# A change to a kernel

A Trainium2 kernel in raw Bass. Each change is traced through the code before it is run; then its result is given, and at the end why.

## The inputs

From the reference program:

~~~python
D_MODEL = 1024
BATCH = 1
SEQ = 256
DEPTH = 1
ROPE_THETA = 500000.0
EPS = 1e-6
Q_BLOCK = 128
A_HEADS = 8
A_KV_HEADS = 2
A_HEAD_DIM = 64
A_ROT_DIM = A_HEAD_DIM // 4
IDX_HEADS = 8
IDX_DIM = 64
IDX_ROT_DIM = IDX_DIM // 4
INDEX_TOPK_MAX = 256
B_HEADS = 8
B_Q_RANK = 256
B_KV_RANK = 128
B_NOPE_DIM = 64
B_ROPE_DIM = 32
B_V_DIM = 64
D_FF = 2816
CONV_WIDTH = 3
A_Q_W = A_HEADS * A_HEAD_DIM
A_KV_W = A_KV_HEADS * A_HEAD_DIM
IDX_Q_W = IDX_HEADS * IDX_DIM
B_OUT_W = B_HEADS * B_V_DIM
IN_SPLITS = [A_Q_W, A_KV_W, A_KV_W, IDX_Q_W, IDX_DIM, IDX_HEADS,
             B_Q_RANK, B_KV_RANK, B_ROPE_DIM, D_MODEL, D_MODEL]
IN_PROJ_W = int(sum(IN_SPLITS))
IN_OFFSETS = [int(o) for o in np.cumsum(IN_SPLITS)[:-1]]
DEPTH_2 = 2
N_MIXERS = 2
N_A_LAYERS = (DEPTH_2 + 1) // 2
N_B_LAYERS = DEPTH_2 // 2
HGRN_EXPAND = 128
HGRN_HEADS = D_MODEL // HGRN_EXPAND
HGRN_FDIM = HGRN_HEADS * HGRN_EXPAND
HGRN_IDIM = D_MODEL // HGRN_HEADS
HGRN_CHUNK = 64
ATTN_HEADS = 8
def setup_inputs(seed=0):
    out = dict(first_inputs(seed))
    for name, value in second_inputs(seed + 1).items():
        if name != "x":
            out[name + "_2"] = value
    return out
def setup_inputs(seed=0):
    import zlib
    import numpy as np
    out = dict(_drawn_inputs(seed))
    spreads = {}
    factors = {'idx_k_norm_g': 3.418,
     'q_a_norm_g': 8.0,
     'kv_a_norm_g': 8.0,
     'norm_ffn_g': 3.147,
     'conv_b': 5.811,
     'norm_mix_2': 3.91,
     'norm_ffn_2': 3.038,
     'hgrn_lb_logits_2': 6.549,
     'hgrn_out_norm_2': 4.887,
     'final_norm_2': 2.829}
    for name, (base, spread) in spreads.items():
        noise = np.random.default_rng([zlib.crc32(name.encode()), seed]).standard_normal(out[name].shape)
        drawn = base * np.exp(spread * noise) if base else spread * noise
        out[name] = __import__('jax').numpy.asarray(drawn.astype(out[name].dtype))
    for name, factor in factors.items():
        out[name] = (out[name] * factor).astype(out[name].dtype)
    return out
~~~

## The kernel

This version passes the check below. Parts that the changes do not touch are left out, as marked.

~~~python
import math
from contextlib import ExitStack
import concourse.bass as bass
import numpy as np
from concourse import mybir
F32 = mybir.dt.float32
F32R = mybir.dt.float32r
I32 = mybir.dt.int32
ALU = mybir.AluOpType
ACT = mybir.ActivationFunctionType
AX_X = mybir.AxisListType.X
P = 128
S = 256
TT = S // P
# ... lines 15 to 18 left out
HEADS = 8
# ... lines 20 to 26 left out
BIAS_LEN = 384
# ... lines 28 to 36 left out
FAR = 1.0e30
UNSEEN = 2.0 ** 100
# ... lines 39 to 44 stand in the diff
    c = np.zeros((P, K_END), np.float32)
    c[:, K_ID:K_ID + P] = np.eye(P)
    dist = S - 1 - np.arange(BIAS_LEN)
# ... lines 48 to 51 left out
    for j in range(BIAS_LEN):
# ... lines 53 to 134 left out
def build(nc, a, out):
    granules, G = plan_granules()
    RING = 3
    GW = 2048
    QK = (2, 3, 4, 5, 6, 7, 8, 9)
    ahead2 = {16: (8,), 17: (9,), 18: (10,), 19: (11,), 20: (12,), 21: (13, 14), 22: (15,)}
    with ExitStack() as ctx:
        def sb(name, shape, dt=F32):
            return ctx.enter_context(nc.sbuf_tensor(name, shape, dt))
        raw = sb("raw", [P, RING, GW])
        w_hi = sb("w_hi", [P, RING, GW], F32R)
        w_lo = sb("w_lo", [P, RING, GW], F32R)
        x_both = sb("x_both", [P, DC, 2, S], F32R)
        x_hi, x_lo = x_both[:, :, 0, :], x_both[:, :, 1, :]
# ... lines 149 to 154 left out
        vcol = sb("vcol", [P, 3, 88])
        stat = sb("stat", [P, 196])
        ident_r = sb("ident_r", [P, P], F32R)
        unseen = sb("unseen", [P, 2, TT, S], F32R)
# ... lines 159 to 165 stand in the diff
            v = work[0:parts, start:start + n]
            names = "abcd"[:len(dims)]
# ... lines 168 to 172 left out
        qi_T = region(7632, HEADS, S, parts=HD)
        qb_T = region(7632, HEADS, S, parts=BQ)
        qa_T = region(9680, HEADS, S, parts=HD)
        kb_T = region(11728, HEADS, S, parts=BQ)
# ... lines 177 to 180 left out
        v_b = region(16592, TT, 512)
# ... lines 182 to 190 left out
        bias_row = xn[0:HEADS, 1, 0:BIAS_LEN]
# ... lines 192 to 210 left out
        km_T = region(2048, HEADS, S)
        v_m = region(4096, TT, D)
        bias = region(6144, HEADS, S)
# ... lines 214 to 231 left out
        ssq_half, var_half = stat[:, 160:178], stat[:, 178:196]
        trig = sb("trig", [P, 2, TT, 24])
# ... lines 234 to 240 stand in the diff
            row_ready half_turned half_hi half_lo grow_in last_gate og_part og_scaled f_half f_sum q_half q_sum
            proj_copied gate_copied ssq6_ready var6_ready rstd6_ready c_scaled idx_ready qk_ready kr_ready
            group_done group_copied uq_part dots_done relu_done relu_used qb_copied qb_ready kv_copied
# ... lines 244 to 250 left out
        raw_in = [ctx.enter_context(nc.semaphore(f"raw_in{i}")) for i in range(RING)]
        x_in = [ctx.enter_context(nc.semaphore(f"x_in{i}")) for i in range(TT)]
        block = ctx.enter_context(nc.Block())
        def granule_views(n):
            name, layer, k0, kc, c0, cols = granules[n]
            dst = raw[:, n % RING, 0:kc * cols].rearrange("p (c n) -> p c n", c=kc)
            return dst, cols
# ... lines 258 to 278 left out
        def _(sp):
            def load(n, i=None, step=None):
                name, layer, k0, kc, c0, cols = granules[n]
# ... lines 282 to 293 left out
                if n >= RING:
                    sp.wait_ge(s["lo_ready"], more + (n - RING + 1))
                sp.dma_start(dst, src).then_inc(raw_in[n % RING], 16)
# ... lines 297 to 307 left out
            dst, cols = granule_views(0)
            c0 = granules[0][4]
            sp.dma_start(dst[:, 0:2, :], first[:, 0:2, c0:c0 + cols]).then_inc(s["first_in"], 16)
            sp.dma_start(dst[:, 2:4, :], first[:, 2:4, c0:c0 + cols]).then_inc(raw_in[0], 16)
# ... lines 312 to 314 left out
            for j in range(3):
                sp.dma_start(vrow[44 * (j % 2):44 * (j % 2) + 44, 1 + j // 2, :], taps[j]).then_inc(s["taps_in"], 16)
            sp.dma_start(vrow[44:88, 2, :], a["conv_b"][0].rearrange("(c p) -> c p", p=P)).then_inc(s["taps_in"], 16)
# ... lines 318 to 328 left out
            sp.dma_start(out[0, 0:P, :], h[:, 0, :]).then_inc(s["out_done"], 16)
            sp.wait_ge(s["out_b"], 2)
            sp.dma_start(out[0, P:S, 512:D], h[:, 1, 512:D]).then_inc(s["out_done"], 16)
            sp.wait_ge(s["out_done"], 48)
        @block.gpsimd
        def _(pool):
# ... lines 335 to 339 left out
            pool.dma_start(pos_i[:, :], a["positions"][0].rearrange("(t p) -> p t", p=P), allow_slow_non_contiguous=True).then_inc(s["pos_in"], 16)
            pool.dma_start(table[0:NBUCKET, :], a["rel_bias_table_2"]).then_inc(s["table_in"], 16)
# ... lines 342 to 347 left out
            pool.wait_ge(s["hi_ready"], 1)
            pool.dma_start(const[:, K_BUCKET:K_END], a["const"][:, K_BUCKET:K_END]).then_inc(s["shapes_in"], 16)
            pool.dma_start(posrow_i, a["positions"][0].partition_broadcast(P)).then_inc(s["posrow_in"], 16)
            pool.dma_start(g_ik, a["idx_k_norm_g"][0].partition_broadcast(P)).then_inc(s["gain_in"], 16)
# ... lines 352 to 374 left out
            pool.dma_start(g_final[:, :], a["norm_final_g"].partition_broadcast(P)).then_inc(s["final_in"], 16)
# ... lines 376 to 382 left out
            for t in range(TT):
                power(var[:, 6 + t:7 + t], rstd[:, 6 + t:7 + t], s["var_ready"], 6 + 2 * t, s["rstd_ready"])
                if t == 0:
                    n = G["hf"]
                    pool.wait_ge(s["row_ready"], step(3, 0, 1))
                    pool.wait_ge(s["hi_ready"], n + 1)
                    pool.wait_ge(s["lo_ready"], n)
                    pool.tensor_tensor(w_lo[:, n % RING, :], raw[:, n % RING, :], f32(w_hi[:, n % RING, :]), ALU.subtract).then_inc(s["lo_ready"], 1)
            for t in range(TT):
                power(var[:, 4 + t:5 + t], rstd[:, 4 + t:5 + t], s["var_ready"], 8, s["rstd_ready"])
            for t in range(TT):
# ... lines 394 to 396 left out
                pool.tensor_tensor(h[:, t, :], scaled[:, t, :], rstd[:, 4 + t:5 + t].broadcast_to((P, D)), ALU.mult).then_inc(s["h_final"], 1)
# ... lines 398 to 402 left out
            pool.wait_ge(s["og_scaled"], 3)
            gain(5, a["norm_ffn_2"][0])
# ... lines 405 to 410 stand in the diff
            for m in range(7, 9):
                inverse_rms(m)
        @block.scalar
        def _(act):
            then = Chain(act, s["act_step"])
            def hi(n, i=None):
                more, turns = (0, 0) if i is None else (6 * i, 32 * i)
                _, _, _, kc, _, cols = granules[n]
                act.wait_ge(raw_in[n % RING], turns + 16 * (n // RING + 1))
                if n >= RING:
                    act.wait_ge(s["products_done"], more + (n - RING + 1))
                act.activation(w_hi[:, n % RING, 0:kc * cols], raw[:, n % RING, 0:kc * cols], ACT.Copy).then_inc(s["hi_ready"], 1)
# ... lines 423 to 425 left out
            def first_operand_hi(c0, c1):
                for c in range(c0, c1):
                    if c % 2 == 0:
                        act.wait_ge(s["xt_done"], c // 2 + 1)
                    act.activation(x_hi[:, c, :], ps[:, c // 2, 256 * (c % 2):256 * (c % 2) + 256], ACT.Copy,
                                   scale=vcol[:, 0, V_MIX1 + c:V_MIX1 + c + 1]).then_inc(s["xhi_ready"], 1)
            def operand_hi(k, t, half, scale=1.0):
                act.wait_ge(s["half_turned"], step(k, t, half))
                act.activation(x_hi[:, 4 * half:4 * half + 4, P * t:P * t + P],
                               ps[:, turned(k, t, half), :].rearrange("p (a b) -> p a b", a=4), ACT.Copy, scale=scale).then_inc(s["half_hi"], 1)
# ... lines 436 to 442 left out
            def units(first, count, scale, psum_scores, copy_o, extra):
                def exps(u):
                    act.wait_ge(s["neg_ready"], u + 1)
                    for j in range(2):
                        src, dst = psum_scores(u, j)
                        ins = act.activation(dst, src, ACT.Exp, scale=scale(u),
                                             bias=neg_max[:, 2 * (u % 2) + j:2 * (u % 2) + j + 1],
# ... lines 450 to 457 left out
                for u in range(first, first + count):
# ... lines 459 to 464 left out
                    act.activation(dst, ps[:, u % 2, 0:n], ACT.Copy).then_inc(s["probT_copied"], 1)
# ... lines 466 to 474 left out
            act.dma_start(const[:, K_ID:K_ID + P], a["const"][:, K_ID:K_ID + P]).then_inc(s["const_in"], 16)
            act.dma_start(vrow[V_MIX1:V_MIX1 + 8, 0, :], a["norm_mix_g"].rearrange("l (c p) -> (l c) p", p=P)).then_inc(s["mix_in"], 16)
            for r, name in ((V_LB, "hgrn_lb_logits_2"), (V_CQ, "q_a_norm_g"), (V_CKV, "kv_a_norm_g")):
                v = a[name]
                v = v.rearrange("l (c p) -> (l c) p", p=P)
                act.dma_start(vrow[r:r + v.shape[0], 0, :], v).then_inc(s["small_in"], 16)
            act.wait_ge(s["vrow_T"], 1)
# ... lines 482 to 488 stand in the diff
            act.wait_ge(raw_in[0], 16)
            act.activation(w_hi[:, 0, first_cols:2 * first_cols], raw[:, 0, first_cols:2 * first_cols], ACT.Copy).then_inc(s["hi_ready"], 1)
            first_operand_hi(4, 8)
# ... lines 492 to 495 left out
            def copy_proj(b):
                c0, c1 = IN_BLOCKS[b]
                act.wait_ge(s["products_done"], 2 * b + 2)
                bank = 4 + 2 * (b % 2)
                act.wait_ge(s["rstd_ready"], 2)
                for t in range(TT):
                    ins = act.activation(proj[:, t, c0:c1], ps[:, bank + t, 0:c1 - c0], ACT.Copy, scale=rstd[:, t:t + 1])
                ins.then_inc(s["proj_copied"], 1)
            def copy_gate(b, last, bank):
                act.wait_ge(s["products_done"], last + 1)
                act.wait_ge(s["gate_scale"], 1)
# ... lines 507 to 509 left out
            def group(n, dst, src):
                act.wait_ge(s["group_done"], n + 1)
                act.activation(dst, src, ACT.Copy).then_inc(s["group_copied"], 1)
# ... lines 513 to 522 left out
            act.activation(ident_r[:, :], ident, ACT.Copy).then_inc(s["ident_ready"], 1)
# ... lines 524 to 533 left out
            for i, (c0, n) in ((1, (C_CQ, 256)), (2, (C_CKV, P))):
                for t in range(TT):
                    ins = act.activation(proj[:, t, c0:c0 + n], proj[:, t, c0:c0 + n], ACT.Copy, scale=rstd6[:, 2 * i + t:2 * i + t + 1])
            ins.then_inc(s["c_scaled"], 1)
            act.wait_ge(s["taps_T"], 1)
            act.activation(vcol[:, 1:3, :].rearrange("p g n -> p (g n)"), ps[:, 3, 0:176], ACT.Copy)
# ... lines 540 to 547 stand in the diff
                act.wait_ge(s["group_done"], 1 + c // 2)
                act.activation(hid_hi[:, c, :], ps[:, GROUP_BANKS[c // 2], 256 * (c % 2):256 * (c % 2) + 256], ACT.Copy,
                               scale=vcol[:, 0, V_CQ + c:V_CQ + c + 1]).then_inc(s["hhi_ready"], 1)
# ... lines 551 to 554 left out
            group(7, kb_T[HD:BQ, :, :], ps[HD:BQ, GROUP_BANKS[7], 0:S].unsqueeze(1).broadcast_to((BQ - HD, HEADS, S)))
# ... lines 556 to 562 left out
            act.wait_ge(s["products_done"], G["uk"] + 1)
            for bank in range(2):
# ... lines 565 to 576 stand in the diff
                group(8 + j, qb_T[:, 2 * j:2 * j + 2, :].rearrange("p a b -> p (a b)"), ps[0:BQ, GROUP_BANKS[8 + j], :])
            group(12, ka_T.rearrange("p a b -> p (a b)"), ps[0:HD, GROUP_BANKS[12], :])
# ... lines 579 to 582 left out
            def copy_o1(u):
                t, j = u % 2, (u % 8) // 2
                dst = (hid_hi if u < 8 else o_T if u < 12 else x_hi)[:, j, P * t:P * t + P]
# ... lines 586 to 591 stand in the diff
                if u < 2:
                    hi(g0 + 1 + u)
# ... lines 594 to 597 left out
                if u == 12:
                    act.wait_ge(s["o_copied"], 12)
                    act.activation(x_hi[:, 0:2, :], o_T[:, 0:2, :], ACT.Copy).then_inc(s["ohi_ready"], 1)
# ... lines 601 to 628 left out
            def ffn(n0, f):
                def take(p, half, n, i=None):
                    act.wait_ge(s["products_done"], (n + 1) if i is None else 6 * i + (n + 1))
                    src = early if (p, half) == (1, 0) else ps[:, 2 * half:2 * half + 2, :]
                    act.activation(up[:, p % 2, 2 * half:2 * half + 2, :], src[:, :, S:2 * S],
                                   ACT.Copy).then_inc(s["up_half"], 1)
                def conv_start(p, half, i=None):
                    par = p % 2
                    first = 2 * (PAIRS * f + p) + half + 1
                    act.wait_ge(s["up_taken"], first if i is None else 4 * i + first)
                    for ft in (2 * half, 2 * half + 1):
# ... lines 640 to 643 left out
                        act.activation(conv[:, par, ft, :], up[:, par, ft, :], ACT.Identity, scale=last, bias=bias_c).then_inc(s["conv_first"], 1)
                def silu(p, i=None):
                    par = p % 2
                    P0 = PAIRS * f + p
                    if f == 0:
                        if p == PAIRS - 1:
                            act.wait_ge(s["last_gate"], 1)
                        else:
                            act.wait_ge(s["conv_done"], P0 + 1 if i is None else 2 * i + (P0 + 1))
                        src = conv[:, par, 0:2, :]
                    else:
                        act.wait_ge(s["up_taken"], 2 * P0 + 1 if i is None else 4 * i + (2 * P0 + 1))
                        src = up[:, par, 0:2, :]
                    act.activation(act_g[:, par, :], src.rearrange("p a b -> p (a b)"), ACT.Silu).then_inc(s["gated"], 1)
                def post_hi(p, i=None):
                    par = p % 2
                    P0 = PAIRS * f + p
                    act.wait_ge(s["hid_ready"], P0 + 1 if i is None else 2 * i + (P0 + 1))
                    if p == PAIRS - 1:
                        act.wait_ge(s["products_done"], n0 + 31)
                    act.activation(hid_hi[:, 2 * par:2 * par + 2, :].rearrange("p a b -> p (a b)"), hid[:, par, :],
                                   ACT.Copy).then_inc(s["hhi_ready"], 1)
# ... lines 666 to 733 left out
            act.dma_start(g_final[:, :], a["final_norm_2"].partition_broadcast(P)).then_inc(s["final2_in"], 16)
            act.dma_start(masks, a["pair_masks"]).then_inc(s["masks_in"], 16)
            for j in range(4):
                act.wait_ge(s["products_done"], nf + j + 1)
                act.activation(K[:, 2 * j:2 * j + 2, :], fq_sums(j)[:, :, S:2 * S], ACT.Copy).then_inc(s["f_half"], 1)
# ... lines 739 to 741 left out
            for j in range(4):
                act.wait_ge(s["products_done"], nf + 5 + j)
                act.activation(Q[:, 2 * j:2 * j + 2, :], fq_sums(4 + j)[:, :, S:2 * S], ACT.Copy).then_inc(s["q_half"], 1)
# ... lines 745 to 749 left out
            def copy_block(b):
                bank = 4 + 2 * (b % 2)
                act.wait_ge(s["products_done"], nf + 8 + 2 * b + 2)
                c = 512 * (b % 2)
                dst = (inp if b < 2 else ogate)[:, :, c:c + 512]
                act.activation(dst, ps[:, bank:bank + 2, :], ACT.Copy if b < 2 else ACT.Sigmoid).then_inc(
                    s["inp_copied"] if b < 2 else s["og_copied"], 1)
            def copy_gate_tile(t):
                act.wait_ge(s["og_part"] if t == 0 else s["products_done"], 1 if t == 0 else nf + 16)
# ... lines 759 to 766 left out
            def copy_corner(level, s0, n):
                act.wait_ge(s["pairs_done"], level + 1)
# ... lines 769 to 771 left out
            nh = nf + 8
# ... lines 773 to 786 left out
            act.activation(pairs_x, ps[:, 4:6, :].rearrange("p a (b c) -> p (a b) c", c=P), ACT.Copy).then_inc(s["cross_copied"], 1)
# ... lines 788 to 794 left out
            hi(nh + 9)
# ... lines 796 to 799 left out
            hi(nh + 10)
            operand_hi(4, 1, 0)
            operand_hi(4, 1, 1)
            hi(nh + 11)
# ... lines 804 to 812 stand in the diff
                act.wait_ge(s["products_done"], n + 1)
                dst = (km_T if i % 2 else qm_T)[:, 2 * (i // 2):2 * (i // 2) + 2, :].rearrange("p a b -> p (a b)")
                act.activation(dst, ps[:, 6 + i % 2, :], ACT.Copy, scale=1.0 if i % 2 else MOBA_SCALE).then_inc(s["mqk_copied"], 1)
            def copy_v(b):
                if b == 0:
                    act.wait_ge(s["products_done"], nm + 2)
                    act.activation(v_m[:, :, 0:512], ps[:, 0:2, :], ACT.Copy).then_inc(s["mv_copied"], 1)
                    return
                for t in range(TT):
                    act.wait_ge(s["mv_part"] if t == 0 else s["products_done"], 1 if t == 0 else nm + 12)
                    act.activation(v_m[:, t, 512:D], ps[:, 6 + t, :], ACT.Copy).then_inc(s["mv_copied"], 1)
# ... lines 824 to 826 left out
            def first_exps(u):
                act.wait_ge(s["neg_ready"], u + 1)
                for j in range(2):
                    src, dst = scores2(u, j)
                    ins = act.activation(dst, src, ACT.Exp, scale=1.0, bias=neg_max[:, j:j + 1], accum_out=row_sum[:, j:j + 1])
                ins.then_inc(s["exp_done"], 1)
            def copy_o2(u):
                t, j = (u - 16) % 2, (u - 16) // 2
                dst = (hid_hi if j < 2 else x_hi)[:, 2 * j:2 * j + 2, P * t:P * t + P]
                act.activation(dst,
                               ps[:, 4 + u % 2, 0:256].rearrange("p (a b) -> p a b", a=2), ACT.Copy).then_inc(s["mo_hi"], 1)
# ... lines 838 to 858 left out
            def scale_half(t):
                act.wait_ge(s["rstd_ready"], 17 + t)
                act.wait_ge(s["half_scaled"], t + 1)
                act.activation(h[:, t, 0:512], scaled[:, t, 0:512], ACT.Copy, scale=rstd[:, 16 + t:17 + t]).then_inc(s["out_a"], 1)
# ... lines 863 to 871 left out
            act.dma_start(out[0, P:S, 0:512], h[:, 1, 0:512]).then_inc(s["out_done"], 16)
        @block.vector
        def _(dve):
            then = Chain(dve, s["dve_step"])
            def lo(n, i=None):
                _, _, _, kc, _, cols = granules[n]
                sl = slice(0, kc * cols)
                dve.wait_ge(s["hi_ready"], (n + 1) if i is None else 6 * i + (n + 1))
                dve.tensor_tensor(w_lo[:, n % RING, sl], raw[:, n % RING, sl], f32(w_hi[:, n % RING, sl]), ALU.subtract).then_inc(s["lo_ready"], 1)
            def lo_of(*ns):
                for n in ns:
# ... lines 883 to 889 stand in the diff
            def operand_lo(k, t, half, scale=1.0):
                dve.wait_ge(s["half_hi"], step(k, t, half))
                at = (slice(None), slice(4 * half, 4 * half + 4), slice(P * t, P * t + P))
                dve.scalar_tensor_tensor(x_lo[at], ps[:, turned(k, t, half), :].rearrange("p (a b) -> p a b", a=4), scale,
                                         f32(x_hi[at]), ALU.mult, ALU.subtract).then_inc(s["half_lo"], 1)
# ... lines 895 to 916 left out
            def add_columns(n0, bank):
                dve.wait_ge(s["products_done"], n0 + 2)
# ... lines 919 to 933 left out
            def out_adds(n0, parts, bank):
                def adds(t):
                    dve.wait_ge(s["part_done"] if t == 0 else s["products_done"], parts if t == 0 else n0 + 4)
                    add(t, 1, bank + t)
                return adds
            def down_ready(n_last, parts, t, c):
# ... lines 940 to 943 left out
                else:
                    dve.wait_ge(s["products_done"], n_last + 1)
# ... lines 946 to 954 left out
            def first_lo(half, ready):
# ... lines 956 to 961 stand in the diff
            first_operand_lo(4, 8)
# ... lines 963 to 967 left out
            dve.tensor_scalar(half_rstd, rstd[:, 0:2], 0.5, None, ALU.mult).then_inc(s["gate_scale"], 1)
# ... lines 969 to 972 left out
            dve.tensor_scalar(w_idx.rearrange("p (t h) -> p t h", t=TT), proj[:, :, C_IW:C_IW + HEADS], HEADS ** -0.5, None, ALU.mult)
            dve.wait_ge(s["pos_in"], 16)
            dve.wait_ge(s["warmed"], 1)
            then(dve.tensor_copy(pos_col, pos_i[:, :]))
            dve.wait_ge(s["shapes_in"], 16)
# ... lines 978 to 1001 left out
            dve.wait_ge(s["gain_in"], 16)
# ... lines 1003 to 1006 left out
            dve.wait_ge(s["posrow_in"], 16)
# ... lines 1008 to 1077 left out
            rotate(proj[:, :, C_QB:C_QB + 768], HEADS, BQ, HD, 16, 8, pool_tmp).then_inc(s["qb_ready"], 1)
            g0 = G["gate"]
# ... lines 1080 to 1086 stand in the diff
                c = 2 * (u % 2)
                n = S if u < 16 or u % 2 == 1 else P
                src = ps[:, 2 + u % 2, 0:2 * n].rearrange("p (a b) -> p a b", a=2)
                if u >= 16:
# ... lines 1091 to 1097 stand in the diff
                    add = (add_b if u < 8 else add_a)[:, u % 2, :].unsqueeze(1).broadcast_to((P, 2, S))
                    if u == 8:
# ... lines 1100 to 1131 left out
            def lo_half(n, half):
                _, _, _, kc, _, cols = granules[n]
                sl = slice(kc * cols // 2 * half, kc * cols // 2 * half + kc * cols // 2)
                dve.wait_ge(s["hi_ready"], n + 1)
# ... lines 1136 to 1144 left out
            def gate_branch_b(c):
                dve.wait_ge(s["products_done"], g0 + 7 + c)
# ... lines 1147 to 1154 left out
            def bounds(u):
                if u == 9:
                    dve.wait_ge(s["taps_done"], 1)
# ... lines 1158 to 1335 left out
            dve.wait_ge(s["final_in"], 16)
# ... lines 1337 to 1367 left out
            dve.wait_ge(s["masks_in"], 16)
            def choose(level):
                dve.wait_ge(s["pairs_done"], level + 1)
                if level >= 1:
                    dve.wait_ge(s["pairs_used"], level)
                m = masks[:, level, :].unsqueeze(1).broadcast_to((P, TT * HEADS, NEAR))
                dve.copy_predicated(near, m, ps[:, level % 2, :].rearrange("p (a b) -> p a b", b=NEAR)).then_inc(s["pairs_used"], 1)
# ... lines 1375 to 1378 left out
            for b in (2, 4, 8, 16, 32, 64):
                total[b] = tot[:, at:at + HEADS * S // b]
                at += HEADS * S // b
            def wider(b):
                both = total[b].rearrange("p (g w) -> p g w", w=2)
                n = HEADS * S // (2 * b)
                k = flat(K).rearrange("p (g w) -> p g w", w=2 * b)[:, :, 0:b]
                q = flat(QA).rearrange("p (g w) -> p g w", w=2 * b)[:, :, b:2 * b]
                if b == 64:
                    half = both.rearrange("p (h t) w -> p h t w", t=TT)
                    dve.tensor_tensor(QA[:, :, P + b:S], QA[:, :, P + b:S], half[:, :, 1, 0:1].broadcast_to((P, HEADS, b)), ALU.mult)
                    dve.tensor_tensor(K[:, :, 0:b], K[:, :, 0:b], half[:, :, 0, 1:2].broadcast_to((P, HEADS, b)),
                                      ALU.mult).then_inc(s["x_ready"], 1)
                    return
                if 2 * b in total:
                    dve.tensor_tensor(total[2 * b].unsqueeze(2), both[:, :, 0:1], both[:, :, 1:2], ALU.mult)
                dve.tensor_tensor(q, q, both[:, :, 0:1].broadcast_to((P, n, b)), ALU.mult)
                dve.tensor_tensor(k, k, both[:, :, 1:2].broadcast_to((P, n, b)), ALU.mult).then_inc(s["x_ready"], 1)
# ... lines 1397 to 1399 left out
            dve.tensor_tensor(flat(QA), flat(Q), flat(F), ALU.mult).then_inc(s["x_ready"], 1)
            lo(nf + 10)
# ... lines 1402 to 1412 stand in the diff
                    lo(nh + 8)
            def gain_gate(t, c):
# ... lines 1415 to 1422 left out
            dve.tensor_tensor(v, v, g_row[:, 0:512].unsqueeze(1).broadcast_to((P, TT, 512)), ALU.mult).then_inc(s["og_scaled"], 1)
# ... lines 1424 to 1430 left out
            lo(nh + 9)
# ... lines 1432 to 1466 left out
            def mout_adds(t):
                for c in range(2):
                    dve.wait_ge(s["part_done"] if t == 0 else s["products_done"], 9 + c if t == 0 else no + 3 + c)
# ... lines 1470 to 1472 left out
            def add_last(t, c):
                if (t, c) == (1, 1):
                    dve.wait_ge(s["products_done"], G["end"])
# ... lines 1476 to 1504 left out
        def _(pe):
            parts = ((x_hi, w_hi), (x_hi, w_lo), (x_lo, w_hi))
            hid_parts = ((hid_hi, w_hi), (hid_hi, w_lo), (hid_lo, w_hi))
            def split_ready(n, i=None):
                pe.wait_ge(s["lo_ready"], (n + 1) if i is None else 6 * i + (n + 1))
            def token_product(n, chunks, bank, first, last, ops=parts, i=None, ready=None, part=None, by_tile=False):
                if part != 1:
                    split_ready(n, i)
                _, _, _, kc, _, cols = granules[n]
# ... lines 1514 to 1532 left out
            def token_tile(n, t, chunks, bank, first, last, ops=parts, ready=None, signals=(), between={}, by_column=False):
                split_ready(n)
                _, _, _, kc, _, cols = granules[n]
                wide = cols // 512
                order = [(kk, c) for c in range(wide) for kk in range(kc)] if by_column else [(kk, c) for kk in range(kc) for c in range(wide)]
                for at, (kk, c) in enumerate(order):
                    for turn in between.get(at, ()):
                        turn_half(*turn)
                    if ready and c == 0:
                        ready(t, chunks + kk)
                    w0 = kk * cols + 512 * c
                    for q, (x, w) in enumerate(ops):
                        ins = pe.matmul(ps[:, bank + 2 * c + t, :], x[:, chunks + kk, P * t:P * t + P], w[:, n % RING, w0:w0 + 512],
                                        start=(first and kk == 0 and q == 0), stop=(last and kk == kc - 1 and q == 2))
                    if at in signals:
                        ins.then_inc(s["part_done"], 1)
                if t == 1:
                    ins.then_inc(s["products_done"], 1)
                return ins
            def feature_product(n, bank, i=None, ready=None):
# ... lines 1553 to 1560 left out
                ins.then_inc(s["products_done"], 1)
            def feature_both(n, bank, i=None):
# ... lines 1563 to 1572 left out
                ins.then_inc(s["products_done"], 1)
            def feature_high(n, banks, t, ready=None, f_turns={}):
                pe.wait_ge(s["hi_ready"], n + 1)
# ... lines 1576 to 1583 left out
            def feature_low(n, banks):
# ... lines 1585 to 1589 left out
                ins.then_inc(s["products_done"], 1)
# ... lines 1591 to 1606 left out
            def keep_busy(bank, count):
                for _ in range(count):
                    pe.matmul(ps[:, bank, 0:P], ident, ident, start=True, stop=True)
            def turn_x(t):
                pe.wait_ge(x_in[t], 16)
                for c in range(DC):
# ... lines 1613 to 1620 stand in the diff
                    ins = pe.transpose(ps[:, turned(k, t, half), P * c:P * c + P], xn[:, t, 512 * half + P * c:512 * half + P * c + P], ident)
                ins.then_inc(s["half_turned"], 1)
            def operand_ready(k):
                def ready(t, c):
                    if c % 4 == 0:
# ... lines 1626 to 1632 stand in the diff
            turn_x(1)
            keep_busy(7, 2)
            def in_block(b, k):
# ... lines 1636 to 1655 stand in the diff
            in_block(1, 0)
            pe.wait_ge(s["taps_in"], 16 * 4)
            for g in range(2):
                ins = pe.transpose(ps[:, 3, 88 * g:88 * g + 88], vrow[0:88, 1 + g, :], ident[0:88, 0:88])
            pe.wait_ge(s["small_in"], 16 * 3)
            pe.transpose(ps[:, 3, 176:176 + V_END], vrow[0:V_END, 0, :], ident[0:V_END, 0:V_END]).then_inc(s["taps_T"], 1)
            pe.wait_ge(s["table_in"], 16)
            pe.wait_ge(s["setup"], 2)
            pe.wait_ge(s["shapes_in"], 16)
            pe.matmul(ps[0:HEADS, 2, 0:BIAS_LEN], table[:, :], const[0:NBUCKET + 1, K_BUCKET:K_BUCKET + BIAS_LEN],
# ... lines 1666 to 1677 left out
            pe.wait_ge(s["taps_done"], 1)
            pe.wait_ge(s["bias_sb"], 1)
# ... lines 1680 to 1708 left out
            ins.then_inc(s["products_done"], 1)
# ... lines 1710 to 1715 left out
            ins.then_inc(s["products_done"], 1)
            n = G["uq"]
            split_ready(n)
            for t in range(TT):
# ... lines 1720 to 1726 left out
                ins.then_inc(s["uq_part"] if t == 0 else s["products_done"], 1)
# ... lines 1728 to 1730 left out
            pe.wait_ge(s["kv_copied"], 1)
# ... lines 1732 to 1915 left out
            def products(level):
                if level >= 1:
                    pe.wait_ge(s["x_ready"], level)
                if level < 6:
                    n, first, apart, bank = NEAR, range(0, P, NEAR), 0, level % 2
                    if level >= 2:
                        pe.wait_ge(s["pairs_used"], level - 1)
# ... lines 1923 to 1928 left out
                for t in range(TT):
                    for head in range(HEADS):
                        at = n * (HEADS * t + head)
# ... lines 1932 to 1936 left out
            nh = nf + 8
            for n in range(8):
# ... lines 1939 to 1943 left out
                if n < 6:
                    token_product(nh + n, 4 * (n % 2), bank, n % 2 == 0, n % 2 == 1)
                else:
                    ins = token_tile(nh + n, 0, 4 * (n % 2), bank, n == 6, n == 7)
                    if n == 7:
                        ins.then_inc(s["og_part"], 1)
                if n == 0:
# ... lines 1951 to 1956 stand in the diff
                ins = pe.matmul(ps[:, 4 + head // 4, P * (head % 4):P * (head % 4) + P], K[:, head, 0:P], QA[:, head, P:S], start=True, stop=True)
            ins.then_inc(s["cross_done"], 1)
            pe.wait_ge(s["pairs_copied"], 3)
            pe.wait_ge(s["inp_copied"], 2)
            def values(t):
                for head in range(HEADS):
                    dst = ps[:, t + 2 * (head // 4), P * (head % 4):P * (head % 4) + P]
                    cols = slice(P * head, P * head + P)
                    ins = pe.matmul(dst, pairs[:, t, head, :], inp[:, t, cols], start=True, stop=(t == 0))
                    if t == 1:
# ... lines 1967 to 1973 stand in the diff
            out_product(G["hout"], 4, 6, 4, [(4, 1, 0), (4, 1, 1)], {1: [(5, 0, 0)], 2: [(5, 0, 1)]})
# ... lines 1975 to 1981 left out
            def values_high(t):
                for g in range(2):
                    pe.wait_ge(s["hi_ready"], nm + g + 1)
                    for k in range(4):
                        ready(t, 4 * g + k)
                        for x in (x_hi, x_lo):
                            pe.matmul(ps[:, t, :], x[:, 4 * g + k, P * t:P * t + P], w_hi[:, (nm + g) % RING, 512 * k:512 * k + 512],
                                      start=(g == 0 and k == 0 and x is x_hi), stop=False)
            def values_low(t, g):
                split_ready(nm + g)
                for k in range(4):
                    ins = pe.matmul(ps[:, t, :], x_hi[:, 4 * g + k, P * t:P * t + P], w_lo[:, (nm + g) % RING, 512 * k:512 * k + 512],
                                    start=False, stop=(g == 1 and k == 3))
                if t == 1:
                    ins.then_inc(s["products_done"], 1)
# ... lines 1997 to 2076 left out
~~~

## The check

Each version is built for the chip and then run in the instruction-level simulator with its race detector on. The run must end, and the outputs must be finite and agree with the reference within bounds. A version can fail by a data race, a semaphore race, a deadlock, NaN or inf, wrong values, a read of memory that it has not written, or a refusal by the build. The simulator fills memory that was never written with NaN and refuses most reads of bytes that still belong to an earlier tile.

## Change 1, to the kernel above

~~~diff
--- before.py
+++ after.py
@@ -39,6 +39,7 @@
 V_MIX1, V_LB, V_CQ, V_CKV, V_END = 0, 8, 24, 26, 27
 K_ID, K_BUCKET, K_FREQ, K_END = 0, 128, 128 + BIAS_LEN, 128 + BIAS_LEN + 24
 MASKED_BY_DVE = range(6, 13)
+COPIES = 16
 MASKED_LEVELS = [1, 2, 4, 8, 16]
 NEAR = 32
 def shape_constants():
@@ -159,7 +160,7 @@
         add_b, add_a = unseen[:, 0], unseen[:, 1]
         work = sb("work", [P, 20688])
         ps = ctx.enter_context(nc.psum_tensor("ps", [P, 8, 512], F32))
-        bias_scratch = nc.dram_tensor("bias_scratch", (P, HEADS, BIAS_LEN), F32, kind="Internal").ap()
+        bias_scratch = nc.dram_tensor("bias_scratch", (COPIES, HEADS, BIAS_LEN), F32, kind="Internal").ap()
         ident = const[:, K_ID:K_ID + P]
         def region(start, *dims, parts=P):
             n = int(np.prod(dims))
@@ -234,7 +235,7 @@
         ang = sb("ang", [P, 4, TT * 24])
         pos_i = sb("pos_i", [P, TT], I32)
         table = sb("table", [NBUCKET + 1, HEADS])
-        names = """small_in mix_in first_in first_hi first_lo gate_scale taps_in pos_in posrow_in const_in shapes_in gain_in table_in masks_in final_in final2_in bias_out bias_in out_done
+        names = """small_in mix_in first_in first_hi first_lo gate_scale first_x taps_in pos_in posrow_in const_in shapes_in gain_in table_in masks_in final_in final2_in bias_out bias_in out_done
             setup warmed vrow_T vcol_done taps_T taps_done bias_ps bias_sb trig_ready
             hi_ready lo_ready products_done
             ssq_ready var_ready rstd_ready  xt_done xhi_ready xlo_ready h_added scaled_done h_final last_added half_scaled half_ready out_a out_b
@@ -405,6 +406,10 @@
             inverse_rms(5)
             pool.wait_ge(s["row_ready"], step(5, 1, 1))
             gain(6, a["norm_mix_2"][1])
+            pool.wait_ge(s["bias_out"], 16)
+            for r in range(0, P, COPIES):
+                skew = bass.AP(bias_scratch.tensor, P - 1 - r, [[HEADS * BIAS_LEN - 1, COPIES], [BIAS_LEN, HEADS], [1, S]])
+                pool.dma_start(bias[r:r + COPIES], skew).then_inc(s["bias_in"], 16)
             inverse_rms(6)
             pool.wait_ge(s["row_ready"], step(6, 1, 1))
             gain(7, a["norm_ffn_2"][1])
@@ -482,7 +487,6 @@
             act.activation(vcol[:, 0, 0:8], ps[:, 4, 0:8], ACT.Copy).then_inc(s["vcol_done"], 1)
             act.wait_ge(s["vcol_done"], 1)
             first_cols = 2 * granules[0][5]
-            first_operand_hi(0, 2)
             act.wait_ge(s["first_in"], 16)
             act.activation(w_hi[:, 0, 0:first_cols], raw[:, 0, 0:first_cols], ACT.Copy).then_inc(s["first_hi"], 1)
             first_operand_hi(2, 4)
@@ -540,8 +544,6 @@
             act.activation(vcol[:, 0, 8:V_END], ps[:, 3, 184:176 + V_END], ACT.Copy).then_inc(s["taps_done"], 1)
             act.wait_ge(s["bias_ps"], 1)
             act.activation(bias_row[:, :], ps[0:HEADS, 2, 0:BIAS_LEN], ACT.Copy).then_inc(s["bias_sb"], 1)
-            act.wait_ge(s["bias_sb"], 1)
-            act.dma_start(bias_scratch.rearrange("t h j -> h t j"), bias_row.unsqueeze(1).broadcast_to((HEADS, P, BIAS_LEN))).then_inc(s["bias_out"], 16)
             hi(5)
             copy_proj(1)
             for c in range(3):
@@ -565,12 +567,14 @@
                 src = ps[:, bank, :].rearrange("p (a b) -> p a b", a=2)
                 act.activation(kb_T[0:HD, 4 * bank:4 * bank + 3:2, :], src[0:HD], ACT.Copy)
                 act.activation(kb_T[0:HD, 4 * bank + 1:4 * bank + 4:2, :], src[HD:P], ACT.Copy)
-            act.wait_ge(s["products_done"], G["uv"] + 1)
-            act.activation(v_b, ps[:, 2:4, :], ACT.Copy).then_inc(s["kv_copied"], 1)
-            for t in range(TT):
+            def copy_qb(t):
                 act.wait_ge(s["uq_part"] if t == 0 else s["products_done"], 1 if t == 0 else G["uq"] + 1)
                 act.activation(proj[:, t, C_QB:C_QB + 768].rearrange("p (a b) -> p a b", a=2), ps[:, 6 - 2 * t:8 - 2 * t, 0:384],
                                ACT.Copy).then_inc(s["qb_copied"], 1)
+            copy_qb(0)
+            act.wait_ge(s["products_done"], G["uv"] + 1)
+            act.activation(v_b, ps[:, 2:4, :], ACT.Copy).then_inc(s["kv_copied"], 1)
+            copy_qb(1)
             g0 = G["gate"]
             hi_of(12, g0)
             for j in range(4):
@@ -586,6 +590,9 @@
                 act.activation(dst, ps[:, 4 + u % 2, 0:P], ACT.Copy).then_inc(s["o_copied"], 1)
             bb, ba = G["branch_b"], G["branch_a"]
             def fill_work(u):
+                if u == 8:
+                    act.wait_ge(s["bias_sb"], 1)
+                    act.dma_start(bias_scratch.rearrange("t h j -> h t j"), bias_row.unsqueeze(1).broadcast_to((HEADS, COPIES, BIAS_LEN))).then_inc(s["bias_out"], 16)
                 if u == 10:
                     act.wait_ge(s["lb_ready"], 1)
                     act.activation(lb_tmp, lb_tmp, ACT.Exp).then_inc(s["lb_ready"], 1)
@@ -804,9 +811,6 @@
             border(5, 5, G["ffn1"])
             ffn(G["ffn1"], 1)
             border(6, 6, G["mq"])
-            act.wait_ge(s["bias_out"], 16)
-            skew = bass.AP(bias_scratch.tensor, P - 1, [[HEADS * BIAS_LEN - 1, P], [BIAS_LEN, HEADS], [1, S]])
-            act.dma_start(bias, skew).then_inc(s["bias_in"], 16)
             nm = G["mq"]
             def copy_qk(i):
                 n = nm + QK[i]
@@ -883,7 +887,10 @@
                     lo(n)
             def first_operand_lo(c0, c1):
                 for c in range(c0, c1):
-                    dve.wait_ge(s["xhi_ready"], 2 * (c // 2) + 2)
+                    if c < 2:
+                        dve.wait_ge(s["first_x"], c + 1)
+                    else:
+                        dve.wait_ge(s["xhi_ready"], 2 * (c // 2))
                     dve.scalar_tensor_tensor(x_lo[:, c, :], ps[:, c // 2, 256 * (c % 2):256 * (c % 2) + 256],
                                              vcol[:, 0, V_MIX1 + c:V_MIX1 + c + 1], f32(x_hi[:, c, :]),
                                              ALU.mult, ALU.subtract).then_inc(s["xlo_ready"], 1)
@@ -956,6 +963,11 @@
                 sl = slice(first_cols * half, first_cols * half + first_cols)
                 dve.wait_ge(ready, 1)
                 return dve.tensor_tensor(w_lo[:, 0, sl], raw[:, 0, sl], f32(w_hi[:, 0, sl]), ALU.subtract)
+            dve.wait_ge(s["vcol_done"], 1)
+            dve.wait_ge(s["xt_done"], 1)
+            for c in range(2):
+                dve.tensor_scalar(x_hi[:, c, :], ps[:, 0, 256 * c:256 * c + 256], vcol[:, 0, V_MIX1 + c:V_MIX1 + c + 1], None,
+                                  ALU.mult).then_inc(s["first_x"], 1)
             first_operand_lo(0, 4)
             first_lo(0, s["first_hi"])
             first_lo(1, s["hi_ready"]).then_inc(s["lo_ready"], 1)
@@ -1080,7 +1092,7 @@
             lo(12)
             largest()
             lo(g0)
-            ROUNDS = {0: 1, 2: 1, 3: 1, 4: 1}
+            ROUNDS = {0: 1, 1: 1, 4: 2}
             assert 4 + sum(ROUNDS.values()) == TOPK // 8
             def maxima(u):
                 dve.wait_ge(s["scores_done"], u + 1)
@@ -1091,7 +1103,7 @@
                     j = (u - 16) // 2
                     biased = probm[:, u % 2, :, 0:n]
                     if u == 16:
-                        dve.wait_ge(s["bias_in"], 16)
+                        dve.wait_ge(s["bias_in"], 16 * (P // COPIES))
                     then(dve.tensor_tensor(biased, src, bias[:, 2 * j:2 * j + 2, S - n:S], ALU.add))
                     src = biased
                 elif u in MASKED_BY_DVE:
@@ -1402,11 +1414,13 @@
             dve.wait_ge(s["x_ready"], 1)
             nh = nf + 8
             for level in range(8):
-                if level < 6:
+                if level < 5:
                     choose(level)
                 if level >= 1:
                     dve.wait_ge(s["pairs_done"], level + 1)
                     wider(2 ** (level - 1))
+                if level == 5:
+                    choose(level)
                 if level < 5:
                     lo(nh + 3 + level)
                 if level == 6:
@@ -1613,8 +1627,11 @@
                     ins = pe.transpose(ps[:, c // 2, 256 * (c % 2) + P * t:256 * (c % 2) + P * t + P], h[:, t, P * c:P * c + P], ident)
                     if t == 1 and c % 2 == 1:
                         ins.then_inc(s["xt_done"], 1)
-            def first_ready(c):
-                pe.wait_ge(s["xlo_ready"], c + 1)
+            def first_ready(c, low):
+                if low:
+                    pe.wait_ge(s["xlo_ready"], c + 1)
+                else:
+                    pe.wait_ge(s["first_x"] if c < 2 else s["xhi_ready"], c + 1 if c < 2 else c - 1)
             def turn_half(k, t, half):
                 pe.wait_ge(s["row_ready"], step(k, t, half))
                 for c in range(4):
@@ -1626,7 +1643,7 @@
                         pe.wait_ge(s["half_lo"], step(k, t, c // 4))
                 return ready
             pe.wait_ge(s["const_in"], 16)
-            keep_busy(7, 4)
+            keep_busy(7, 2)
             turn_x(0)
             pe.wait_ge(s["mix_in"], 16)
             pe.transpose(ps[:, 4, 0:8], vrow[0:8, 0, :], ident[0:8, 0:8]).then_inc(s["vrow_T"], 1)
@@ -1636,20 +1653,22 @@
                 token_product(2 * b + k, 4 * k, 4 + 2 * (b % 2), k == 0, k == 1)
             def first_product(n, chunks):
                 _, _, _, kc, _, cols = granules[n]
-                for low in range(2):
-                    if low:
-                        split_ready(n)
-                    for k in range(kc):
-                        if not low:
-                            first_ready(chunks + k)
-                            if n == 0 and k == 0:
-                                pe.wait_ge(s["first_hi"], 1)
-                            if n == 1 or k == 2:
-                                pe.wait_ge(s["hi_ready"], n + 1)
-                        for t in range(TT):
-                            for x, w in (((x_hi, w_lo),) if low else ((x_hi, w_hi), (x_lo, w_hi))):
-                                ins = pe.matmul(ps[:, 4 + t, 0:cols], x[:, chunks + k, P * t:P * t + P], w[:, n % RING, cols * k:cols * k + cols],
-                                                start=(n == 0 and not low and k == 0 and x is x_hi), stop=(n == 1 and low == 1 and k == kc - 1))
+                for k0 in (0, 2):
+                    if n == 0 and k0 == 0:
+                        pe.wait_ge(s["first_hi"], 1)
+                    else:
+                        pe.wait_ge(s["hi_ready"], n + 1)
+                    for x in (x_hi, x_lo):
+                        for k in (k0, k0 + 1):
+                            first_ready(chunks + k, x is x_lo)
+                            for t in range(TT):
+                                pe.matmul(ps[:, 4 + t, 0:cols], x[:, chunks + k, P * t:P * t + P], w_hi[:, n % RING, cols * k:cols * k + cols],
+                                          start=(n == 0 and k == 0 and x is x_hi), stop=False)
+                split_ready(n)
+                for k in range(kc):
+                    for t in range(TT):
+                        ins = pe.matmul(ps[:, 4 + t, 0:cols], x_hi[:, chunks + k, P * t:P * t + P], w_lo[:, n % RING, cols * k:cols * k + cols],
+                                        start=False, stop=(n == 1 and k == kc - 1))
                 ins.then_inc(s["products_done"], 1)
             first_product(0, 0)
             first_product(1, 4)
@@ -1951,6 +1970,7 @@
                     pe.wait_ge(s["q_ready"], 4)
                     pe.wait_ge(s["f_ready"], 1)
                 products(n)
+            token_tile(nh + 6, 1, 0, 6, True, False)
             pe.wait_ge(s["x_ready"], 8)
             pe.wait_ge(s["og_copied"], 1)
             for head in range(HEADS):
@@ -1967,7 +1987,6 @@
                         ins = pe.matmul(dst, pairs_x[:, head, :], inp[:, 0, cols], start=False, stop=True)
                 ins.then_inc(s["o_done"], 1)
             values(0)
-            token_tile(nh + 6, 1, 0, 6, True, False)
             pe.wait_ge(s["cross_copied"], 1)
             values(1)
             token_tile(nh + 7, 1, 4, 6, False, True, between={1: [(4, 0, 0)], 2: [(4, 0, 1)]})
~~~

### Trace

1. The hunks, in order.
 - `COPIES = 16` is new.
 - `bias_scratch` (DRAM) shrinks from 128 to 16 copies.
 - Semaphore `first_x` is added.
 - Pool gets a wait on `bias_out` and eight DMAs into `bias` (work columns 6144 to 8191), each adding 16 to `bias_in`.
 - ACT loses `first_operand_hi(0, 2)`, and with it two increments of `xhi_ready`.
 - ACT's scratch store moves from after `bias_sb` to `fill_work(8)`.
 - ACT's copy of tile 0 of qb (banks 6, 7) moves ahead of the `v_b` copy (banks 2, 3).
 - ACT's skewed load is removed.
 - DVE waits in `first_operand_lo` change, and DVE now writes `x_hi` chunks 0 and 1 from bank 0.
 - `ROUNDS` changes, and the `bias_in` threshold becomes 128.
 - `choose(5)` moves behind `wider(16)`.
 - PE gets a new `first_ready`, a shorter `keep_busy`, and a rewritten `first_product`.
 - `token_tile(nh + 6, 1, ...)` (bank 7) moves ahead of the cross products.

2. Skewed load, addresses. Originally partition p read from 127 + 3071p, that is copy p, index 127 - p. Now, with p = r + i, it reads from 127 - r + 3071i, that is copy i, index 127 - r - i = 127 - p.
 - First trip: r = 0, i = 0 gives index 127.
 - Middle trip: r = 64, i = 5 gives index 58.
 - Last trip: r = 112, i = 15 gives index 0.
 The highest index is 127 + 255 = 382, below 384, and row 15 is the last copy. All copies are equal, so the values match.

3. `bias_in`. Eight DMAs give 128, and DVE waits for `16 * (P // COPIES)` = 128. Several DMAs in flight share the semaphore. The Trainium skill's DMA page warns that an intermediate value says nothing about which bytes landed, but this wait asks for the complete total, so no partial count can meet it.

4. Scratch store against its reader. ACT writes 16 copies and adds 16 to `bias_out`; Pool waits for `s["bias_out"], 16` before the first load. DRAM write-before-read is closed by that wait. Destination `scratch.rearrange("t h j -> h t j")` and source broadcast `(HEADS, COPIES, BIAS_LEN)` agree at 8 x 16 x 384. `bias_sb` is one increment and ACT waits on it.

5. Does `bias_row` survive until u = 8? It is `xn[0:HEADS, 1, 0:BIAS_LEN]`. The printed consumers of xn are the transposes in `turn_half`, after `row_ready`, for operands past the first mixer. The old ACT wait on `bias_out` stood at the far end, after `border(6, 6, ...)`, so the ordering of the xn rewrite against the store lies in left-out lines. A wait on `bias_out` there would still hold the rewrite. If such a wait stood before work that unit 8 needs, it would be a cycle; the printed lines show none. This stays a residual risk.

6. Is `bias` free at its new, earlier write? Pool now issues the loads after `row_ready` at `step(5, 1, 1)`, while `ffn(G["ffn1"], 1)` is running, instead of after `border(6, 6, ...)`. Does a feed-forward buffer cover work columns 6144 to 8191? `up`, `conv`, `act_g`, `hid` are defined in left-out lines, so their addresses cannot be formed. The second mixer's buffers are finished with by then, since the row for operand 5 is built from the output product that consumes them. The printed neighbours (`km_T` 2048, `v_m` 4096) do not reach 6144. No printed conflict.

7. First operand, hi part. DVE waits `vcol_done` 1 and `xt_done` 1, then writes `x_hi[:, 0]` and `[:, 1]` from `ps[:, 0, 256 * c:...]`. `xt_done` = 1 comes with the transpose t = 1, c = 1, the last PE write to bank 0 in `turn_x`, so PE and DVE do not meet there. ACT no longer reads bank 0. The operation is one PSUM input, a `[P, 1]` scalar, SBUF output, legal on VectorE, and multiplies as ACT's scale did.

8. Counting `xhi_ready`: ACT now starts at c = 2, so after chunk c it stands at c - 1.
 - DVE waits `2 * (c // 2)`: c = 2 and 3 need 2 (chunks 2, 3 done); c = 4 needs 4; c = 7 needs 6, the total. Each covers ACT's whole read of the bank, so no bank is shared by ACT and DVE at once.
 - PE waits c - 1: c = 2 needs 1, c = 7 needs 6.
 - For c < 2 both use `first_x` at c + 1, which also gives DVE a same-engine semaphore, one of the cures that the vector page names for a read after write.
 Other waits on `xhi_ready` are not printed.

9. `first_product` by hand, n = 0, kc = 4.
 - k0 = 0: wait `first_hi`; x_hi for k = 0, 1 into banks 4 and 5, with `start` at k = 0 once per t; then x_lo for k = 0, 1 after `xlo_ready` 1, 2.
 - k0 = 2: wait `hi_ready` 1, the same for k = 2, 3.
 - Then `split_ready(0)` and x_hi with w_lo for all four.
 For n = 1 the wait is `hi_ready` 2, chunks 4 to 7, no start, stop at k = 3. Twelve products per tile and granule, as before. Bank 4 held `vrow_T`: PE starts there only after `first_x`, which follows `vcol_done`, after ACT's copy.
 Cycle? DVE `first_operand_lo(0, 4)` needs ACT chunks 2, 3, which need `first_in` and `xt_done` 2 from PE's `turn_x(1)`, earlier in PE order. None needs a product. No cycle.

10. qb copy. PE runs two earlier products, then uq (t = 0 raises `uq_part`), and waits `kv_copied` only afterwards. ACT's `copy_qb(0)` thus waits on a signal that does not depend on `kv_copied` in printed lines; the inner lines of uq are left out. Banks 6, 7 are read while t = 1 goes to banks 4, 5. `copy_qb(1)` still needs `G["uq"] + 1`, after `kv_copied` was raised.

11. `ROUNDS`: 1 + 1 + 2 = 4, as before, so the assert gives the same 8. The last round still falls at u = 4, ahead of `if u == 8`. Its consumer of the per-u count is left out.

12. Level 5. `wider(16)` waits `pairs_done` 6, so products(5) has read K and QA; its raise of `x_ready` can now release products(6) before `choose(5)` reads bank 1. Products(6) takes a branch that is left out, and its bank with it; `level % 2` serves only levels below 6. If it were bank 1 this would race; `choose(4)` on bank 0 still precedes `x_ready` 6. For level 7, `x_ready` 7 follows `choose(5)` on the DVE queue. Not shown to collide.

13. Moved token tile. t = 1, bank 6 gives bank 7. The cross products use banks 4, 5 and values banks 0 to 3. `split_ready(nh + 6)` was already met for t = 0. The `products_done` increment remains the next in sequence, ahead of nh + 7, and ACT's `copy_gate_tile(1)` waits for nf + 16, the second one. `hi(nh + 9)` overwrites slot (nh + 6) % 3 only after nh + 7 products, which now includes all reads of that slot. No wait is crossed that the tile feeds backwards.

14. Weighing. All printed arithmetic and semaphore counts close. The riskiest new access is Pool's early write into `bias`, ordered behind `pool.wait_ge(s["row_ready"], step(5, 1, 1))`; next come the late read of `bias_row` and level 6's unseen bank. None is shown to fail, so a pass is forecast; if it fails, a data race comes first.

Verdict before the run: it passes the check (chance of passing: 72 in 100).

### Result

The version failed with a data race.

~~~text
RaceCondition: Single-core race (core 0)
READ(vcol) without proper synchronization with prior op WRITE(vcol) which is Activation instruction #38, but this READ is only synchronized with Activation instructions through #36.
Prior Instruction I-638 : ACT Activation out=[dt.float32@vcol_set+8:[[264, 128], [1, 19]]] in=[dt.float32@ps_set+1720:[[4096, 128], [1, 19]], 0, 1, 0] func=ActivationFunctionType.Copy  update:S[taps_done]++1
Current Instruction I-649 : ACT Activation wait:S[group_done]>=1 out=[dt.float32r@hid_hi_set:[[1024, 128], [1, 256]]] in=[dt.float32@ps_set:[[4096, 128], [1, 256]], 0, dt.float32@vcol_set+24:[[264, 128], [1, 1]], 0] func=ActivationFunctionType.Copy  update:S[hhi_ready]++1
~~~

## Trying a fix

The message names two ACT instructions. The prior one, #38, writes `vcol[:, 0, 8:V_END]` and raises `taps_done`. The current one reads `vcol` at offset 24, `V_CQ`, into `hid_hi` behind `group_done` 1, which orders ACT only through #36. `hi(5)` and `copy_proj(1)` in between do not wait for #38 either. The kernel used to run #38, the `bias_row` copy, then `act.wait_ge(s["bias_sb"], 1)`. That copy follows #38 on ACT, so the wait covered #38 as well. Change 1 moved the wait with the scratch store to `fill_work(8)`, after the `V_CQ` reads. A repair can supply a same-engine wait or an explicit drain before the loop. `taps_done` there would cover #38; `bias_sb` in its old place also covers the `bias_row` copy and any left-out reader. The store can stay late. No other printed reader shows the slip.

~~~diff
--- before.py
+++ after.py
@@ -545,4 +545,5 @@
             act.wait_ge(s["bias_ps"], 1)
             act.activation(bias_row[:, :], ps[0:HEADS, 2, 0:BIAS_LEN], ACT.Copy).then_inc(s["bias_sb"], 1)
+            act.wait_ge(s["bias_sb"], 1)
             hi(5)
             copy_proj(1)
~~~

The restored wait is met by ACT's own preceding copy, so it adds no cycle and no count, and it orders both `vcol` writes before the `V_CQ` reads. The later wait in `fill_work(8)` stays and is already met. What remains are faults that this stop may have hidden: the early write into `bias`, the rewrite of `xn` after the late store, and the bank of level 6. Their deciding lines are left out, so a pass is likely but not sure. Chance of passing: 80 in 100.

The patched version passed the check.

The pass confirms that the restored wait cures the race and that no further fault stops this check; the patched version was not run on a chip. The wait also holds `hi(5)` behind the `bias_row` copy, which the `V_CQ` reads do not need, and leaves the one in `fill_work(8)` redundant. The store stays late. "No other printed reader shows the slip" says nothing of left-out lines. No hunk was tested alone.

## Why change 1 failed

By the check's message, program order on ACT does not order a write and a later read; a wait or an explicit drain must. The Trainium skill's vector page agrees: it measured a ScalarE accumulator output read stale as the next `scale`. Before the change, the wait for the store protected these reads too. Chip harm is unclear: that page says one intervening DVE op removes staleness, but gives no such figure for ScalarE.

The trace in hindsight. Step 4 stopped short: "`bias_sb` is one increment and ACT waits on it" is true, but it checked the wait only for the scratch store at its new place. Step 1 recorded only that the store moves, and no step asked what else the wait served. PE does wait on `taps_done` and `bias_sb`, but whether its first `group_done` comes after those waits is in left-out lines, and the trace did not ask. Step 8 had used the same-engine rule for DVE, so it was at hand.

Step 14's "All printed arithmetic and semaphore counts close" speaks of counts and does not show order, so the pass it forecast did not follow; only its fallback, that a data race would come first, proved right. The places it ranked as risks, the early `bias` load, the late `bias_row` read and level 6's bank, are untouched by the patch, and the patched version passed. The recounts in steps 2, 3, 8, 9 and 11 hold.

To carry over. When a change moves or removes a wait, list every earlier write that the wait also proved complete, not only the one its visible user needs. Then check that each read or rewrite of the written bytes, and each rewrite of the read ones, between the old and new places, `[P, 1]` scale operands included, is still covered by some other wait or an explicit drain; if the wait is removed, check every later such access.
